# A change to a kernel

A Trainium2 kernel in raw Bass. Each change is traced through the code before it is run; then its result is given, and at the end why.

## The inputs

From the reference program:

~~~python
D_MODEL = 1024
BATCH = 1
SEQ = 1024
DEPTH = 2
N_MIXERS = 2
N_LRU_LAYERS = (DEPTH + N_MIXERS - 1) // N_MIXERS
N_RWKV_LAYERS = DEPTH // N_MIXERS
D_RNN = 1280
LRU_BLOCKS = 10
LRU_BLOCK = D_RNN // LRU_BLOCKS
CONV_WIDTH = 4
LRU_C = 8.0
LRU_MIN_RAD = 0.9
LRU_MAX_RAD = 0.999
RW_HEAD = 64
RW_HEADS = D_MODEL // RW_HEAD
LORA_DECAY = 64
LORA_AAA = 64
LORA_MV = 32
LORA_GATE = 160
N_SHIFT_MIX = 6
RW_GN_EPS = 64e-5
D_FF = ((8 * D_MODEL // 3 + 255) // 256) * 256
D_PLE = 256
RMS_EPS = 1e-6
_first_inputs = first_inputs
_narrow_inputs = first_inputs
DEPTH_2 = 1
D_MIX = D_MODEL
D_SSM = D_MIX // 2
D_ATTN = D_MIX // 2
SSM_GROUP_CH = 16
SSM_GROUPS = D_SSM // SSM_GROUP_CH
SSM_STATE = 64
HEAD_DIM = 64
N_HEADS = D_ATTN // HEAD_DIM
KV_HEADS = 2
Q_PER_KV = N_HEADS // KV_HEADS
WINDOW = 128
BLOCK = 128
EPS = 1e-6
SPLIT_SIZES = (D_SSM, D_SSM, N_HEADS * HEAD_DIM, KV_HEADS * HEAD_DIM, KV_HEADS * HEAD_DIM, D_ATTN)
D_IN = sum(SPLIT_SIZES)
def setup_inputs(seed=0):
    out = dict(first_inputs(seed))
    for name, value in second_inputs(seed + 1).items():
        if name != "x":
            out[name + "_2"] = value
    return out
def setup_inputs(seed=0):
    import zlib
    import numpy as np
    out = dict(_drawn_inputs(seed))
    spreads = {}
    factors = {'ssm_b_glu_2': 8.0, 'attn_sinks_2': 3.68, 'pl_b_gate_2': 8.0}
    for name, (base, spread) in spreads.items():
        noise = np.random.default_rng([zlib.crc32(name.encode()), seed]).standard_normal(out[name].shape)
        drawn = base * np.exp(spread * noise) if base else spread * noise
        out[name] = jnp.asarray(drawn.astype(out[name].dtype))
    for name, factor in factors.items():
        out[name] = (out[name] * factor).astype(out[name].dtype)
    return out
~~~

## The kernel

This version passes the check below. Parts that the changes do not touch are left out, as marked.

~~~python
from contextlib import ExitStack
import concourse.bass as bass
import numpy as np
from concourse import mybir
F32 = mybir.dt.float32
F32R = mybir.dt.float32r
BF16 = mybir.dt.bfloat16
ACT = mybir.ActivationFunctionType
ALU = mybir.AluOpType
AXX = mybir.AxisListType.X
P = 128
T = 1024
D = 1024
KD = D // P
HALF = 512
NT = T // P
# ... lines 17 to 21 left out
RMS_EPS = 1e-6
# ... lines 23 to 38 left out
STREAM = [("hawk_in", 20, 1024, 1280), ("hawk_out", 8, 1280, 1280)]
# ... lines 40 to 51 left out
        self.sem = ctx.enter_context(nc.semaphore(name))
        self.base = 0
class Chain:
    def __init__(self, ctx, nc, name):
        self.sem = ctx.enter_context(nc.semaphore(name))
        self.at = 0
    def link(self, eng, ins):
        ins.then_inc(self.sem, 1)
        self.at = self.at + 1
        eng.wait_ge(self.sem, self.at)
    def enter(self, i, per, first=0):
        self.base = self.at
        self.at = i * per + (self.base - first * per)
    def leave(self, per, times):
        self.at = self.base + per * times
class Shared:
    pass
def col(g, name, i=0):
    c = VCOL[name]
    return g.vec[:, bass.ds(c + i, 1)] if not isinstance(i, int) else g.vec[:, c + i:c + i + 1]
def load_blocks(sp, g, k, q):
    name, n, *width = STREAM[k]
    first = g.first_block[k]
# ... lines 75 to 79 left out
    first = g.first_block[k]
# ... lines 81 to 89 left out
def stream_phase(sp, pool, nc, g, k):
    pairs = STREAM[k][1] // 2
# ... lines 92 to 97 left out
def keep_busy(nc, g, b, n):
    rows = g.ident[:].bitcast(BF16).rearrange("p (o s) -> p o s", o=1).broadcast_to([P, 2, 2 * P])
    for _ in range(n):
        nc.tensor.matmul(g.ps[:, b, :], g.ident[:, 0:P // 2].bitcast(BF16), rows, start=True, stop=True)
def product(nc, g, s, units, xh, xl, acc, at=0, ready=None, start=True, stop=True):
    for kt in range(units):
# ... lines 104 to 111 left out
def paired(pe, nc, g, first, units, xh, xl, acc, tail=None, between=None, lead=0):
# ... lines 113 to 115 left out
    for kt in range(units):
# ... lines 117 to 125 left out
def alone(pe, nc, g, first, units, xh, xl, acc, lead=0, at=0, between=None, last_at=None):
# ... lines 127 to 134 left out
def banks(g, b):
    return g.ps[:, b:b + 2, :]
def flat(ap):
    return ap.rearrange("p a b -> p (a b)")
def norm_act(act, nc, g, src, tmp, summed=False, between=None):
    if not summed:
        for kt in range(KD):
            if kt >= 2:
                act.wait_ge(g.sq_used.sem, g.sq_used.base + kt - 1)
            act.wait_ge(g.src_loaded[kt].sem, 16)
            nc.scalar.activation(tmp.sq[:, kt % 2, :], src[:, kt, :], ACT.Square).then_inc(g.sq_ready.sem, 1)
    act.wait_ge(g.ms_ready.sem, g.ms_ready.base + 1)
    nc.scalar.activation(tmp.root[:], tmp.ms[:], ACT.Sqrt).then_inc(g.root_ready.sem, 1)
    if between is not None:
        between()
    act.wait_ge(g.bc_done.sem, g.bc_done.base + 1)
    nc.scalar.activation(tmp.rstd[:], flat(banks(g, 6)), ACT.Copy).then_inc(g.rstd_ready.sem, 1)
def norm_dve(dve, nc, g, tmp, summed=False):
    if not summed:
        for kt in range(KD):
            dve.wait_ge(g.sq_ready.sem, g.sq_ready.base + kt + 1)
            if kt == 0:
                ins = nc.vector.tensor_copy(g.sumsq[:], tmp.sq[:, 0, :])
            else:
                dve.wait_ge(g.sq_used.sem, g.sq_used.base + kt)
                ins = nc.vector.tensor_tensor(g.sumsq[:], g.sumsq[:], tmp.sq[:, kt % 2, :], ALU.add)
            ins.then_inc(g.sq_used.sem, 1)
    dve.wait_ge(g.ss_done.sem, g.ss_done.base + 1)
    nc.vector.tensor_scalar(tmp.ms[:], g.ps[:, 6, 0:NT], 1.0 / D, RMS_EPS, ALU.mult, ALU.add).then_inc(g.ms_ready.sem, 1)
    dve.wait_ge(g.root_ready.sem, g.root_ready.base + 1)
    g.chain_dve.link(dve, nc.vector.reciprocal(tmp.inv[:], tmp.root[:]))
    for j in range(NT):
        ins = nc.vector.tensor_scalar(tmp.diag[:, j, :], g.ident[:], tmp.inv[:, j:j + 1], None, ALU.mult)
    ins.then_inc(g.diag_ready.sem, 1)
def norm_pe(pe, nc, g, tmp):
    sums_pe(pe, nc, g)
    spread_pe(pe, nc, g, tmp)
# ... lines 172 to 174 left out
        ins = nc.tensor.matmul(g.ps[:, 6, j:j + 1], g.sumsq[:, j * P:(j + 1) * P], g.ones[:, 0:1], start=True, stop=True)
# ... lines 176 to 180 left out
    for hf in (0, 1):
        ins = nc.tensor.matmul(g.ps[:, 6 + hf, :], g.ones[:], flat(tmp.diag[:, 4 * hf:4 * hf + 4, :]), start=True, stop=True)
    ins.then_inc(g.bc_done.sem, 1)
def norm_advance(g):
    for s, n in ((g.sq_ready, KD), (g.sq_used, KD), (g.ms_ready, 1), (g.root_ready, 1), (g.ss_done, 1),
                 (g.diag_ready, 1), (g.bc_done, 1), (g.rstd_ready, 1)):
        s.base += n
def norm_temps(ctx, nc, g):
    t = Shared()
    t.sq = ctx.enter_context(nc.sbuf_tensor(g.name("sq"), [P, 2, T], F32))
    small = ctx.enter_context(nc.sbuf_tensor(g.name("norm_small"), [P, 3 * NT], F32))
    norm_views(t, g, small)
    return t
def norm_views(t, g, small):
    t.ms, t.root, t.inv = (small[:, n * NT:(n + 1) * NT] for n in range(3))
    t.rstd = t.sq[:, 0, :]
    t.diag = g.sumsq[:].rearrange("p (j q) -> p j q", j=NT)
    t.xn = (t.sq[:, 1, :], g.sumsq[:])
def normed_dve(dve, nc, g, gain, tmp, xh, xl, summed=False, between=None):
# ... lines 200 to 203 left out
    def lo(kt):
        dve.wait_ge(g.xhi_ready.sem, g.xhi_ready.base + kt + 1)
        nc.vector.tensor_tensor(xl[:, kt, :], tmp.xn[kt % 2], xh[:, kt, :].bitcast(F32), ALU.subtract).then_inc(g.x_split.sem, 1)
    for kt in range(KD):
# ... lines 208 to 213 left out
def normed_act(act, nc, g, tmp, xh, summed=False, between=None):
    norm_act(act, nc, g, g.h, tmp, summed, between)
    for kt in range(KD):
# ... lines 217 to 223 left out
def deferred_act(act, nc, g, gain, tmp, xh, between=None):
    for kt in range(KD):
# ... lines 226 to 234 left out
    for kt in range(KD):
# ... lines 236 to 256 left out
    for kt in range(KD):
# ... lines 258 to 260 left out
def last_blocks_dve(dve, nc, g, sq, rows, add, before=0):
    for kt in range(KD):
# ... lines 263 to 272 left out
        ins = nc.vector.tensor_scalar(tmp.diag[:, j, :], g.ident[:], tmp.inv[:, j:j + 1], None, ALU.mult)
# ... lines 274 to 277 left out
        for hf in (0, 1):
            last = nc.tensor.matmul(acc[:, hf, :], w[:, s, c:c + P], x[:, hf, :], start=start and n == 0, stop=stop and n == 2)
    return last
def carry_wait(nc, g):
    nc.scalar.activation(g.gap[:, 1:2], g.ones[:, 0:1], ACT.Copy)
def clear_sum(dve, nc, g):
    g.chain_dve.link(dve, nc.vector.memset(g.sumsq[:], 0.0))
def sum_square(dve, nc, g, q, s, sq, before=0):
    dve.wait_ge(g.sq_used.sem, q * 2 + (g.sq_used.base + before + s))
    dve.wait_ge(g.sq_ready.sem, q * 2 + (g.sq_ready.base + before + s + 1))
    nc.vector.tensor_tensor(g.sumsq[:], g.sumsq[:], sq[:, s, :], ALU.add).then_inc(g.sq_used.sem, 1)
def split_dve(dve, nc, g, src, xh, xl, n):
    for kt in range(n):
# ... lines 291 to 293 left out
    for kt in range(n):
# ... lines 295 to 297 left out
def split_pair(ctx, nc, g, n):
    hi = ctx.enter_context(nc.sbuf_tensor(g.name("xh"), [P, n, T], F32R))
    lo = ctx.enter_context(nc.sbuf_tensor(g.name("xl"), [P, n, T], F32R))
    return hi, lo
def dense_pe(pe, nc, g, k, units, xh, xl, lead, rest, together=False):
    first = g.first_block[k]
    pairs = STREAM[k][1] // 2
# ... lines 305 to 309 left out
        paired(pe, nc, g, first, units, xh, xl, (banks(g, 0), banks(g, 2)), lead=lead)
    else:
        alone(pe, nc, g, first, units, xh, xl, banks(g, 0), lead=lead).then_inc(g.block_done.sem, 1)
# ... lines 313 to 317 left out
def hawk(nc, g):
    with ExitStack() as ctx:
        prod = ctx.enter_context(nc.sbuf_tensor("lru_prod", [P, KR, T], F32))
# ... lines 321 to 326 left out
def rwkv(nc, g):
    with ExitStack() as ctx:
        nxt = ctx.enter_context(nc.sbuf_tensor("rw_next", [P, 10, T], F32))
        small = ctx.enter_context(nc.sbuf_tensor("rw_small", [P, KD + NC], F32))
# ... lines 331 to 336 left out
        ple(nc, g, block, m, 1, total=True)
# ... lines 338 to 343 left out
    m.stage = placed(nc, g, "ffn_stage", [P, 2, T], 120)
    m.eh, m.el = (placed(nc, g, n, [P, 3, HALF], 128 + 6 * k, F32R) for k, n in enumerate(("ffn_wh", "ffn_wl")))
    m.wsum = placed(nc, g, "ffn_wsum", [P, 2, HALF], 140)
    m.tmp = Shared()
    m.tmp.sq = placed(nc, g, "sq", [P, 2, T], 144)
    norm_views(m.tmp, g, placed(nc, g, "norm_small", [P, 3 * NT], 152))
    operands = lambda even, odd, sums: {B11: even[:, 0], T4_: even[:, 1], B21: odd[:, 0], B22: odd[:, 1], T2_: sums[:, 0], T3_: sums[:, 1], T1_: sums[:, 2]}
    m.hi, m.lo = operands(m.xh_even, m.xh_odd, m.xh_sums), operands(m.xl_even, m.xl_odd, m.xl_sums)
# ... lines 352 to 354 left out
    m.ffn_rows.hi, m.ffn_rows.lo = ([(even, odd)[kt % 2][:, :, kt // 2, :] for kt in range(KD)] for even, odd in ((m.xh_even, m.xh_odd), (m.xl_even, m.xl_odd)))
# ... lines 356 to 358 left out
    m.ple_rows.hi, m.ple_rows.lo = [m.tile_hi[i] for i in free], [m.tile_lo[i] for i in free]
    m.ph, m.pl = (placed(nc, g, n, [P, 2, T], 112 + 8 * k, F32R) for k, n in enumerate(("ple_ph", "ple_pl")))
    m.pt = placed(nc, g, "ple_pt", [P, 2, T], 128)
    m.ple_rstd = placed(nc, g, "ple_rstd", [P, T], 136)
    m.sg = placed(nc, g, "ple_sg", [P, 2, T], 64)
    m.gained = placed(nc, g, "ple_gained", [P, 2, T], 72)
    m.gt = placed(nc, g, "ple_gt", [P, T], 88)
    m.gained_sum = placed(nc, g, "ple_gained_sum", [P, T], 92)
    return m
def hawk_in(nc, g, prod):
    k = g.phase["hawk_in"]
    first = g.first_block[k]
    ch = g.chain_dve
    with ExitStack() as ctx:
        xh, xl = split_pair(ctx, nc, g, KD)
        sb = lambda name, shape, dt=F32: ctx.enter_context(nc.sbuf_tensor(g.name(name), shape, dt))
# ... lines 375 to 380 left out
        tmp = Shared()
        tmp.sq = buf[:, 0:2, :]
        small = sb("lru_small", [P, 3 * NT + 8 * KR])
        norm_views(tmp, g, small)
        rstd = prod[:, KR - 1, :]
# ... lines 386 to 515 left out
        for s_, n in ((g.lam_abs, 1), (g.lam_exp, 1), (g.sp_ready, 1), (g.hhi_ready, KR), (g.sg_ready, KR), (g.xhi_ready, KD),
                      (g.x_split, KD), (g.xc_ready, KR), (g.rch_ready, KR), (g.rc_split, KR), (g.r_ready, KR),
                      (g.gates_read, KR), (g.a_ready, KR), (g.q_ready, KR), (g.root2_ready, KR), (g.prod_ready, KR)):
# ... lines 519 to 521 left out
    first = g.first_block[k]
    xh, xl = (placed(nc, g, n, [P, KR, T], 64 + 40 * at, F32R) for at, n in enumerate(("hawk_xh", "hawk_xl")))
    m.ffn_rows.after = KR
# ... lines 525 to 550 left out
    first = g.first_block[k]
    att = placed(nc, g, "rw_att", [P, KD, T], 0)
    xh, xl = (placed(nc, g, n, [P, KD, T], 64 + 32 * at, F32R) for at, n in enumerate(("rw_o_xh", "rw_o_xl")))
    m.ffn_rows.after = KD
    @block.sync
    def _(sp):
        for kt in range(KD):
# ... lines 558 to 578 left out
def add_to_h(dve, nc, g, first, s, q, acc=0):
    dve.wait_ge(g.block_done.sem, q * 2 + (first + s + 1))
    ht = g.h[:, q * 2 + s, :] if isinstance(q, int) else flat(g.h[:, bass.ds(q * 2 + s, 1), :])
# ... lines 582 to 588 left out
def ffn(nc, g, block, mem, layer):
    k_in = g.phase[f"ffn_in{layer}"]
    first = g.first_block[k_in]
# ... lines 592 to 596 left out
    rows, nxt = mem.ffn_rows, mem.ple_rows
    eh, el, wsum, part, stage, tmp = mem.eh, mem.el, mem.wsum, mem.part, mem.stage, mem.tmp
    nxt.after = KD + 2
    rstd = [tmp.rstd[:, hf * HALF:(hf + 1) * HALF] for hf in (0, 1)]
    sg, hid = tmp.sq[:, 1, :], g.sumsq[:]
# ... lines 602 to 673 left out
    def _(pool):
        def add(out, a, b, op):
            nc.gpsimd.tensor_tensor(out, a, b, op).then_inc(g.weight_sum.sem, 1)
        def low(m, n):
            hi, lo = slot(n)
# ... lines 679 to 708 left out
    def _(pe):
        def combined(m, n, acc, ready=None):
            hi, lo = slot(n)
# ... lines 712 to 745 left out
        for kt in range(KD):
# ... lines 747 to 753 left out
        for kt in range(KD):
# ... lines 755 to 870 left out
    def _(dve):
        ch = g.chain_dve
        def gained(out, kt, part, less):
# ... lines 874 to 901 left out
        def gate(m, hf, factor):
            if hf == 0:
                dve.wait_ge(g.product_done.sem, prods(m, A12))
                dve.wait_ge(g.half_ready.sem, m * 2 + (g.half_ready.base - 1))
                nc.vector.tensor_tensor(gated[0], acc[A12], t1, ALU.add).then_inc(g.gate_sum.sem, 1)
            else:
                dve.wait_ge(g.product_done.sem, prods(m, S4_))
                dve.wait_ge(g.fourth_part.sem, m + g.fourth_part.base)
                nc.vector.tensor_tensor(gated[1], acc[S4_], u2, ALU.add).then_inc(g.gate_sum.sem, 1)
            dve.wait_ge(g.gate_sum.sem, m * 2 + (g.gate_sum.base + hf + 1))
            nc.vector.tensor_tensor(gated[hf], gated[hf], factor[hf], ALU.mult).then_inc(g.gate_part.sem, 1)
# ... lines 913 to 946 left out
        dve.wait_ge(g.rstd_ready.sem, g.rstd_ready.base + 1)
        dve.wait_ge(g.block_done.sem, first + 1)
        nc.vector.tensor_tensor(sg, flat(banks(g, 0)), tmp.rstd, ALU.mult).then_inc(g.gate_part.sem, 2)
# ... lines 950 to 955 left out
        nc.vector.tensor_tensor(sg, sg, tmp.rstd, ALU.mult).then_inc(g.gate_done.sem, 2)
        dve.wait_ge(g.gate_done.sem, g.gate_done.base + 2)
        dve.wait_ge(g.block_done.sem, first + 2)
        nc.vector.tensor_tensor(hid, flat(banks(g, 2)), sg, ALU.mult).then_inc(g.half_ready.sem, 2)
# ... lines 960 to 1003 left out
        with dve.Fori(1, KD // 2 - 1) as q:
# ... lines 1005 to 1013 left out
        for n in (0, 1):
            dve.wait_ge(g.xhi_ready.sem, g.xhi_ready.base + KD + n + 1)
            nc.vector.tensor_tensor(mem.pl[:, n, :], mem.pt[:, n, :], mem.ph[:, n, :].bitcast(F32), ALU.subtract).then_inc(g.x_split.sem, 1)
        with dve.Fori(0, KD // 2) as q:
# ... lines 1018 to 1021 left out
        last_blocks_dve(dve, nc, g, tmp.sq, nxt, lambda kt: add_to_h(dve, nc, g, first_out[2], kt % 2, kt // 2), KD)
    norm_advance(g)
    for s_, n in ((g.xhi_ready, KD), (g.x_split, KD), (g.row_scaled, KD // 2), (g.t_raw, KD), (g.t_high, 16), (g.t_low, 16),
# ... lines 1025 to 1029 left out
        s_.base += n
def ple(nc, g, block, mem, layer, total=False):
    k = g.phase[f"ple{layer}"]
    first = g.first_block[k]
    rows, tmp, ph, pl = mem.ple_rows, mem.tmp, mem.ph, mem.pl
    rstd, sg, gt, gained, gained_sum = mem.ple_rstd[:], mem.sg, mem.gt[:], mem.gained, mem.gained_sum
# ... lines 1036 to 1042 left out
    def _(pe):
        def gate(s, kt, acc):
            return unit(nc, g, s, kt, rows.hi[kt], rows.lo[kt], acc, kt == 0, kt == KD - 1)
        def embedding(s, acc):
            return product(nc, g, s, 2, ph, pl, acc, at=KD)
        pe.wait_ge(g.w_split.sem, first + 1)
        pe.wait_ge(g.acc_free.sem, first - 1)
        for kt in range(KD):
# ... lines 1051 to 1053 left out
            gate(0, kt, banks(g, 0))
        pe.wait_ge(g.acc_free.sem, first)
        embedding(0, banks(g, 2)).then_inc(g.block_done.sem, 1)
        spread_pe(pe, nc, g, tmp)
        pe.wait_ge(g.w_split.sem, first + 2)
        for kt in range(KD):
# ... lines 1060 to 1075 stand in the diff
            for n, src in enumerate((g.sumsq, gained_sum)):
                for j in range(NT):
                    last = nc.tensor.matmul(g.ps[:, 6, n * NT + j:n * NT + j + 1], src[:, j * P:(j + 1) * P], g.ones[:, 0:1], start=True, stop=True)
            last.then_inc(g.totals_done.sem, 1)
    @block.scalar
    def _(act):
        act.wait_ge(g.ms_ready.sem, g.ms_ready.base + 1)
# ... lines 1083 to 1098 stand in the diff
        diag_dve(dve, nc, g, tmp)
        dve.wait_ge(g.rstd_ready.sem, g.rstd_ready.base + 1)
# ... lines 1101 to 1131 stand in the diff
RW_W, RW_A, RW_G, RW_R, RW_K, RW_V = range(6)
DECAY = -float(np.exp(-0.5))
LEVELS = (2, 4, 8, 16)
# ... lines 1135 to 1154 left out
LORAS = [("rw_w", 1, ACT.Tanh, "w0", RW_W), ("rw_a", 1, ACT.Copy, "a0", RW_A), ("rw_g", 2, ACT.Sigmoid, None, RW_G)]
# ... lines 1156 to 1163 left out
def rw_mixes(nc, g, nxt, small):
    with ExitStack() as ctx:
        sb = lambda name, shape, dt=F32: ctx.enter_context(nc.sbuf_tensor(g.name(name), shape, dt))
        xn = nxt[:].rearrange("p n t -> p (n t)")[:, 10 * T - KD * (1 + T):].rearrange("p (k t) -> p k t", k=KD)
# ... lines 1168 to 1172 left out
        stage = sb("rw_stage", [P, 2, T])
# ... lines 1174 to 1176 left out
        reset, tiny, norm_eps = core_constants(g)
        by_chunk = lambda ap: ap.rearrange("p (c t) -> p c t", c=NC)
        halves = lambda ap: ap.rearrange("p (a b) -> p a b", a=2)
# ... lines 1180 to 1188 stand in the diff
        nth_hidden = lambda n: SPLIT_AT[NL] + AHEAD if n == NL else SPLIT_AT[n + 1] - 1
        low_count = lambda i, kt: g.x_split.base + nth(i, kt) + 1
        hidden_low_count = lambda n: g.x_split.base + nth_hidden(n) + 1
        stored = lambda i, q: 64 * i + 16 * q
        with nc.Block(no_gpsimd_drain=True) as block:
            @block.sync
            def _(sp):
                def load(name, q, s):
                    k = g.phase[name]
                    sp.wait_ge(g.w_split.sem, g.first_block[k] + 2 * q + s - 1)
                    sp.dma_start(g.wraw[:, s, 0:STREAM[k][2 + s]], g.wdram[name][s][q]).then_inc(g.w_loaded[s].sem, 16)
                def store(i, ms):
                    for m in ms:
                        sp.wait_ge(g.lora_read.sem, g.lora_read.base + i * KD + m + 1)
                        sp.dma_start(g.rw_dram[LORAS[i][4], m % 2][m // 2], stage[:, m % 2, :]).then_inc(g.kept[m % 2].sem, 16)
# ... lines 1204 to 1236 left out
            def _(pe):
# ... lines 1238 to 1257 left out
                def hidden(i):
                    parts = LORAS[i][1]
                    pe.wait_ge(g.w_split.sem, first_of(i) + 2 * parts)
# ... lines 1261 to 1263 left out
                    down(i, 0, kt)
                def head_sum(src, b):
# ... lines 1266 to 1273 stand in the diff
                    pe.wait_ge(g.x_split.sem, low_count(0, kt))
                    down(0, 0, kt)
                    keep_busy(nc, g, 3, 4)
                for i in (0, 1):
                    keep_busy(nc, g, 3, 16)
                    hidden(i)
                    up(i, 0)
                    up(i, 1)
                    pe.wait_ge(g.w_split.sem, first_of(i + 1) + 1)
# ... lines 1283 to 1287 left out
                pe.wait_ge(g.w_split.sem, first_of(2) + 2)
# ... lines 1289 to 1291 left out
                keep_busy(nc, g, 7, 12)
# ... lines 1293 to 1295 left out
                keep_busy(nc, g, 3, 14)
                for i in (3, 4, 5):
                    first = first_of(i)
                    def block(q, s):
                        pe.wait_ge(g.w_split.sem, q * 2 + (first + s + 1))
                        pe.wait_ge(g.acc_free.sem, q * 2 + (first + s - 1))
                        return product(nc, g, s, KD, xh, xl, banks(g, 2 * s))
                    pe.wait_ge(g.w_split.sem, first + 1)
# ... lines 1304 to 1307 left out
                    if i < 5:
                        with pe.Fori(1, KD // 2 - 1) as q:
# ... lines 1310 to 1322 left out
                    pe.wait_ge(g.w_split.sem, first + KD)
# ... lines 1324 to 1328 left out
                keep_busy(nc, g, KEY_BANK, 16)
            @block.scalar
            def _(act):
                def shifted(i, kt):
                    if i == 0:
                        act.wait_ge(g.rows_normed.sem, g.rows_normed.base + kt + 1)
# ... lines 1335 to 1338 left out
                    nc.scalar.activation(mix[kt % 3], xn[:, kt, 0:T], ACT.Copy, scale=coef[:, 0, MIXES[i], kt:kt + 1]).then_inc(g.shifted.sem, 1)
# ... lines 1340 to 1344 left out
                def keep(i, q, s):
                    first = first_of(i)
                    act.wait_ge(g.block_done.sem, q * 2 + (first + s + 1))
                    act.wait_ge(g.kept[s].sem, q * 16 + (g.kept[s].base + stored(i, 0)))
                    nc.scalar.activation(stage[:, s, :], flat(banks(g, 2 * s)), ACT.Copy).then_inc(g.acc_free.sem, 1)
# ... lines 1350 to 1356 stand in the diff
                    act.wait_ge(g.block_done.sem, first + s + 1)
                    if n:
                        act.wait_ge(g.x_split.sem, hidden_low_count(n - 1))
                    if n == NL:
                        act.wait_ge(g.kept[1].sem, g.kept[1].base + stored(2, 0))
                    nc.scalar.activation(hid[n], flat(banks(g, 2 * s)), func).then_inc(g.acc_free.sem, 1)
# ... lines 1363 to 1365 left out
                def output(i, m):
# ... lines 1367 to 1375 left out
                    if bias:
                        nc.scalar.activation(stage[:, s, :], flat(out), ACT.Sigmoid, bias=col(g, bias, m)).then_inc(g.lora_read.sem, 1)
                    else:
                        nc.scalar.activation(stage[:, s, :], flat(out), ACT.Copy).then_inc(g.lora_read.sem, 1)
# ... lines 1380 to 1416 left out
                for i in (3, 4, 5):
                    if i < 5:
                        with act.Fori(0, KD // 2 - 1) as q:
# ... lines 1420 to 1431 left out
                    else:
# ... lines 1433 to 1435 left out
                        nc.scalar.activation(kk, kx, ACT.Copy, scale=col(g, "k_k", 0))
                        nc.scalar.activation(t1, kx, ACT.Square, scale=col(g, "k_k", 0)).then_inc(g.kksq_ready.sem, 1)
                        act.wait_ge(g.scanned.sem, g.scanned.base + 1)
                        nc.scalar.activation(e1, c, ACT.Exp, scale=DECAY)
                        nc.scalar.activation(e2, c, ACT.Exp, scale=-DECAY).then_inc(g.risen.sem, 1)
# ... lines 1441 to 1444 left out
                        nc.scalar.activation(c, a, ACT.Identity, scale=col(g, "k_a", 0), bias=k_rest[:, 0:1]).then_inc(g.blend_ready.sem, 1)
                        nc.scalar.activation(sw, sw, ACT.Exp, scale=DECAY).then_inc(g.exp_ready.sem, 1)
                        keep(i, 1, 1)
                        act.wait_ge(g.kksum_done.sem, g.kksum_done.base + 1)
                        nc.scalar.activation(key_rates, key_rates, ACT.Ln, scale=float(HD), bias=tiny).then_inc(g.kklog_ready.sem, 1)
                        act.wait_ge(g.kklog_ready.sem, g.kklog_ready.base + 1)
                        nc.scalar.activation(key_rates, key_rates, ACT.Exp, scale=-0.5).then_inc(g.kkinv_ready.sem, 1)
                        with act.Fori(2, KD // 2) as q:
# ... lines 1453 to 1455 left out
            def _(dve):
                ch = g.chain_dve
                gain = g.vec[:, VCOL["norm_mix1"]:VCOL["norm_mix1"] + KD].rearrange("p (o k) -> p o k", o=1).broadcast_to([P, 6, KD])
                mu = g.vec[:, VCOL["mu0"]:VCOL["mu0"] + 6 * KD].rearrange("p (o k) -> p o k", o=6)
                nc.vector.memset(xn[:, :, 0:1], 0.0)
                ch.link(dve, nc.vector.tensor_tensor(coef[:, 0], mu, gain, ALU.mult))
                nc.vector.tensor_tensor(coef[:, 1], gain, coef[:, 0], ALU.subtract)
                nc.vector.memset(tiny, 1e-37)
                nc.vector.memset(norm_eps, GN_EPS)
# ... lines 1465 to 1475 stand in the diff
                def hidden_low(n):
                    dve.wait_ge(g.xhi_ready.sem, g.xhi_ready.base + nth_hidden(n) + 1)
                    nc.vector.tensor_tensor(ll[:, n % 2, :], hid[n], lh[:, n % 2, :].bitcast(F32), ALU.subtract).then_inc(g.x_split.sem, 1)
                row(0)
                row(1)
                for i, n in enumerate(MIXES):
                    for kt in range(KD):
                        dve.wait_ge(g.shifted.sem, g.shifted.base + i * KD + kt + 1)
                        nc.vector.scalar_tensor_tensor(mix[kt % 3], xn[:, kt, 1:1 + T], coef[:, 1, n, kt:kt + 1], mix[kt % 3],
# ... lines 1485 to 1502 left out
                nc.vector.scalar_tensor_tensor(c, r, col(g, "r_k", 0), kx, ALU.mult, ALU.mult).then_inc(g.rk_ready.sem, 1)
                dve.wait_ge(g.kkinv_ready.sem, g.kkinv_ready.base + 1)
# ... lines 1505 to 1511 stand in the diff
                      (g.mask_loaded, 16)):
            s_.base += n
def rw_core(nc, g, nxt, small):
    with ExitStack() as ctx:
        sb = lambda name, shape, dt=F32: ctx.enter_context(nc.sbuf_tensor(g.name(name), shape, dt))
# ... lines 1517 to 1523 left out
        Nlow, Nc = (by_tile(level[:, 0, n * HALF:(n + 1) * HALF]) for n in (0, 1))
        Nm = by_tile(level[:, 1, :])
        GU = level[:].rearrange("p h (j s) -> p h j s", j=NT)
        inv = sb("rw_inverse", [P, 6, HALF])
        D, DTc = (by_tile(inv[:, n, :]) for n in (0, 1))
        X, DT = (by_tile(inv[:, n:n + 2, :].rearrange("p a b -> p (a b)")) for n in (2, 4))
# ... lines 1530 to 1534 left out
        at, bt, kt, rt = (now[:, n, :] for n in range(4))
        y1, ht, y2 = (end[:, n, :] for n in range(3))
        bonus = [end[:, n, :] for n in (3, 4)]
        gg = g.sumsq[:]
# ... lines 1539 to 1551 left out
        block_bank = lambda b: g.ps[:, b, 0:HALF // 2].rearrange("p (j s) -> p j s", j=NT)
        twice = lambda ap: ap.rearrange("p j (o s) -> p j o s", o=1).broadcast_to([P, NT, 2, BLK])
        halved = lambda ap: ap.rearrange("p j (a s) -> p j a s", a=2)
        quarters = [slice(n * BLK, (n + 1) * BLK) for n in range(4)]
        bank = lambda b: g.ps[:, b, :].rearrange("p (j s) -> p j s", j=NT)
        pair = lambda b: g.ps[:, b:b + 2, :].rearrange("p c (j s) -> p c j s", j=NT)
        both = lambda b: g.ps[:, b:b + 2, :].rearrange("p h (j s) -> p (h j) s", j=NT)
# ... lines 1559 to 1570 left out
        with nc.Block(no_gpsimd_drain=True) as block:
            @block.sync
            def _(sp):
# ... lines 1574 to 1582 left out
                def gate(m):
                    if m:
                        sp.wait_ge(g.att_stored.sem, g.att_stored.base + 16 * m)
                    sp.dma_start(gg, g.rw_tile[RW_G][m]).then_inc(g.gate_loaded.sem, 16)
# ... lines 1587 to 2120 left out
NH = 8
WIN = 2 * P
MASKED = -1e30
U_, Q_, KEY_, VAL_, ZS_, ZA_ = 0, 4, 8, 9, 10, 14
NPROJ = 18
# ... lines 2126 to 2141 left out
        rows, at, cols = key
        first = at.start if isinstance(at, slice) else at
# ... lines 2144 to 2146 left out
def second_block(nc, g):
    with ExitStack() as ctx:
        low = ctx.enter_context(nc.sbuf_tensor("b2_low", [P, KD, T], F32))
        with ExitStack() as mid:
            proj = Slots(low, mid.enter_context(nc.sbuf_tensor("b2_high", [P, NPROJ - KD, T], F32)))
# ... lines 2152 to 2161 left out
def b2_in(nc, g, proj, t):
    k = g.phase["b2_in"]
    first = g.first_block[k]
    with ExitStack() as ctx:
        xh, xl = split_pair(ctx, nc, g, KD)
        gains = ctx.enter_context(nc.sbuf_tensor(g.name("b2_gains"), [P, KD], F32))
        small = ctx.enter_context(nc.sbuf_tensor(g.name("b2_small"), [P, 6, NT], F32))
        ms, root, inv1, ms2, inv2, inv = (small[:, n, :] for n in range(6))
        diag = g.sumsq[:].rearrange("p (j q) -> p j q", j=NT)
        diag1 = proj[:, NPROJ - 1, :].rearrange("p (j q) -> p j q", j=NT)
        rstd, rstd1 = g.sumsq[:], proj[:, NPROJ - 2, :]
        ch = g.chain_dve
        with nc.Block(no_gpsimd_drain=True) as block:
# ... lines 2175 to 2224 left out
            def _(dve):
# ... lines 2226 to 2229 left out
                def lo(kt):
# ... lines 2231 to 2258 left out
                        nc.vector.scalar_tensor_tensor(g.h[:, kt, :], g.h[:, kt, :], col(g, "norm_final", kt), rstd1, ALU.mult, ALU.mult).then_inc(g.rows_normed.sem, 1)
# ... lines 2260 to 2279 left out
def attention(nc, g, proj, t):
    with ExitStack() as ctx:
        sb = lambda name, shape, dt=F32: ctx.enter_context(nc.sbuf_tensor(g.name(name), shape, dt))
# ... lines 2283 to 2286 left out
        diag = sb("at_diag", [P, NH, P])
# ... lines 2288 to 2450 left out
    link = lambda ins: ch.link(dve, ins)
# ... lines 2452 to 2464 left out
def s5_small(ctx, nc, g, t):
    sb = lambda name, shape, dt=F32: ctx.enter_context(nc.sbuf_tensor(g.name(name), shape, dt))
# ... lines 2467 to 2472 left out
def s5_buffers(ctx, nc, g, t):
    sb = lambda name, shape, dt=F32: ctx.enter_context(nc.sbuf_tensor(g.name(name), shape, dt))
# ... lines 2475 to 2479 left out
    t.kt = sb("s5_kernel", [P, HALF])
# ... lines 2481 to 2485 left out
    link = lambda ins: g.chain_dve.link(dve, ins)
# ... lines 2487 to 2493 left out
    link = lambda ins: g.chain_dve.link(dve, ins)
# ... lines 2495 to 2505 left out
    link = lambda ins: g.chain_dve.link(dve, ins)
# ... lines 2507 to 2518 left out
        ins = nc.vector.tensor_tensor(out, t.t0, t.den, ALU.mult)
# ... lines 2520 to 2523 left out
    link = lambda ins: g.chain_dve.link(dve, ins)
# ... lines 2525 to 2531 left out
        ins = nc.vector.tensor_tensor(split(t.bb[:, part, :]), t0, t1, op)
# ... lines 2533 to 2537 left out
    link = lambda ins: g.chain_pool.link(pool, ins)
# ... lines 2539 to 2542 left out
        ins = nc.gpsimd.tensor_copy(split(t.lamb[:, part, :]), wide(x))
# ... lines 2544 to 2554 left out
        ins = nc.gpsimd.tensor_tensor(t.ct[:, e + 1, 1].rearrange("p s c -> p (s c)"), p0[:, 1, :], p1[:, 0, :], ALU.subtract)
# ... lines 2556 to 2570 left out
    link = lambda ins: g.chain_pool.link(pool, ins)
# ... lines 2572 to 2589 left out
def s5(nc, g, proj, t):
    with ExitStack() as ctx:
        sb = lambda name, shape, dt=F32: ctx.enter_context(nc.sbuf_tensor(g.name(name), shape, dt))
# ... lines 2593 to 2699 left out
def glu(nc, g, proj):
    k = g.phase["glu"]
    first = g.first_block[k]
    n = 4
    with ExitStack() as ctx:
        xh, xl = split_pair(ctx, nc, g, n)
        sg = ctx.enter_context(nc.sbuf_tensor(g.name("glu_sg"), [P, T], F32))
# ... lines 2707 to 2735 left out
def b2_out(nc, g, proj):
    k = g.phase["b2_out"]
    first = g.first_block[k]
    src = proj[:, ZS_:ZS_ + KD, :]
    sq = proj[:, KEY_:KEY_ + 2, :]
# ... lines 2741 to 2772 left out
def post(nc, g, proj):
    k = g.phase["pl"]
    first = g.first_block[k]
    with ExitStack() as ctx:
        sb = lambda name, shape, dt=F32: ctx.enter_context(nc.sbuf_tensor(g.name(name), shape, dt))
        xh, xl = split_pair(ctx, nc, g, KD)
        ph, pl = split_pair(ctx, nc, g, 2)
        pt = sb("pt", [P, 2, T])
        sg = pt
        tmp = Shared()
        small = sb("post_small", [P, 3 * NT])
        tmp.sq = sb("post_rows", [P, 2, T])
        norm_views(tmp, g, small)
        rstd, gt = tmp.sq[:, 0, :], tmp.sq[:, 1, :]
        with nc.Block(no_gpsimd_drain=True) as block:
# ... lines 2788 to 2838 left out
            def _(dve):
# ... lines 2840 to 2844 left out
                def lo(kt):
# ... lines 2846 to 2853 left out
                with dve.Fori(0, KD // 2) as q:
                    g.chain_dve.enter(q, 2)
                    for s in (0, 1):
                        dve.wait_ge(g.sg_ready.sem, q * 2 + (g.sg_ready.base + s + 1))
                        g.chain_dve.link(dve, nc.vector.tensor_tensor(gt, flat(banks(g, 4 * s + 2)), sg[:, s, :], ALU.mult))
                        ht = flat(g.h[:, bass.ds(q * 2 + s, 1), :])
# ... lines 2860 to 2895 left out
def make_signals(ctx, nc, g):
# ... lines 2897 to 2901 left out
    g.w_split = signal("w_split")
    g.block_done = signal("block_done")
    g.acc_free = signal("acc_free")
# ... lines 2905 to 2909 left out
    g.rows_normed = signal("rows_normed")
    g.h_added = signal("h_added")
    g.rows_scaled = signal("rows_scaled")
    g.gate_scaled = signal("gate_scaled")
    g.gained_ready = signal("gained_ready")
    g.gained_used = signal("gained_used")
# ... lines 2916 to 3029 left out
    g.lamt_done = signal("lamt_done")
    g.lamt_read = signal("lamt_read")
    g.ct_ready = signal("ct_ready")
# ... lines 3033 to 3058 left out
    g.half_ready = g.lamb_ready
    g.hidden_stored = g.bias_loaded
# ... lines 3061 to 3066 stand in the diff
    with ExitStack() as ctx:
        g = Shared()
        make_signals(ctx, nc, g)
# ... lines 3070 to 3083 left out
        g.phase = {ph[0]: n for n, ph in enumerate(STREAM)}
        g.first_block, at = [], 2
        for ph in STREAM:
            g.first_block.append(at)
            at += ph[1]
        g.w_loaded = [Signal(ctx, nc, f"w_loaded{s}") for s in (0, 1)]
        g.kept = [Signal(ctx, nc, f"kept{s}") for s in (0, 1)]
        g.chain_dve = Chain(ctx, nc, "dve_chain")
# ... lines 3092 to 3095 left out
        g.whi = ctx.enter_context(nc.sbuf_tensor("whi", [P, 2, WMAX], F32R))
        g.wlo = ctx.enter_context(nc.sbuf_tensor("wlo", [P, 2, WMAX], F32R))
        g.sumsq = ctx.enter_context(nc.sbuf_tensor("sum_of_squares", [P, T], F32))
        g.vec = ctx.enter_context(nc.sbuf_tensor("vectors", [P, NV], F32))
        g.ident = ctx.enter_context(nc.sbuf_tensor("ident", [P, P], F32))
        g.ones = ctx.enter_context(nc.sbuf_tensor("ones", [P, P], F32))
        g.count_start = ctx.enter_context(nc.sbuf_tensor("count_start", [P, 3], F32))
        g.ps = ctx.enter_context(nc.psum_tensor("ps", [P, 8, HALF], F32))
# ... lines 3104 to 3117 left out
def _weights(i):
    w = {}
    def pairs(name, a):
# ... lines 3121 to 3199 left out
~~~

## The check

Each version is built for the chip and then run in the instruction-level simulator with its race detector on. The run must end, and the outputs must be finite and agree with the reference within bounds. A version can fail by a data race, a semaphore race, a deadlock, NaN or inf, wrong values, a read of memory that it has not written, or a refusal by the build. The simulator fills memory that was never written with NaN and refuses most reads of bytes that still belong to an earlier tile. The race detector takes semaphore waits and drains, with what follows from them, as order. Queue order serves between TensorE's matmuls and transposes, except in the row-tile case below; on another engine it does not order a compute instruction's write after an earlier compute instruction's read, whatever the distance. It also counts as data races, when nothing orders them, two engines on one PSUM bank and 32-partition quadrant, reads included; two matmuls from different row tiles of one tiling mode into one bank and quadrant; and two Pool instructions in which different Q7 cores both read or both write the same 16 partitions, the cores being counted from each operand's start partition. A wait on an engine's compute instruction covers its earlier compute instructions. Most reads of SBUF or PSUM bytes last written under another tensor's name are refused, padding included.

## Change 1, to the kernel above

~~~diff
--- before.py
+++ after.py
@@ -1060,16 +1060,48 @@
             gate(1, kt, banks(g, 4))
         pe.wait_ge(g.rstd_ready.sem, g.rstd_ready.base + 1)
         embedding(1, banks(g, 6)).then_inc(g.block_done.sem, 1)
-        with pe.Fori(1, KD // 2) as q:
+        def whole_block(q, s):
+            pe.wait_ge(g.w_split.sem, q * 2 + (first + s + 1))
+            pe.wait_ge(g.acc_free.sem, q * 2 + (first + s - 1))
+            for kt in range(KD):
+                gate(s, kt, banks(g, 4 * s))
+            embedding(s, banks(g, 4 * s + 2)).then_inc(g.block_done.sem, 1)
+        def half_unit(kt, hi, lo, bank, hf, start, stop):
+            for n, (w, x) in enumerate(((g.whi, hi), (g.whi, lo), (g.wlo, hi))):
+                last = nc.tensor.matmul(g.ps[:, bank + hf, :], w[:, 1, kt * P:(kt + 1) * P], x, start=start and n == 0, stop=stop and n == 2)
+            return last
+        def half_sums(hf):
+            pe.wait_ge(g.sq_used.sem, g.sq_used.base + 2 * KD + hf)
+            for j in range(4 * hf, 4 * hf + 4):
+                last = nc.tensor.matmul(g.ps[:, 0, j:j + 1], g.sumsq[:, j * P:(j + 1) * P], g.ones[:, 0:1], start=True, stop=True)
+            last.then_inc(g.ss_done.sem, 1)
+        def half_spread(hf):
+            pe.wait_ge(g.diag_ready.sem, g.diag_ready.base + 2 + hf)
+            nc.tensor.matmul(g.ps[:, 2 + hf, :], g.ones[:], flat(tmp.diag[:, 4 * hf:4 * hf + 4, :]), start=True, stop=True).then_inc(g.bc_done.sem, 1)
+        with pe.Fori(1, KD // 2 - (0 if total else 1)) as q:
             for s in (0, 1):
-                pe.wait_ge(g.w_split.sem, q * 2 + (first + s + 1))
-                pe.wait_ge(g.acc_free.sem, q * 2 + (first + s - 1))
+                whole_block(q, s)
+        if not total:
+            whole_block(KD // 2 - 1, 0)
+            pe.wait_ge(g.w_split.sem, first + KD)
+            pe.wait_ge(g.acc_free.sem, first + KD - 2)
+            for hf in (0, 1):
+                cut = slice(hf * HALF, (hf + 1) * HALF)
                 for kt in range(KD):
-                    gate(s, kt, banks(g, 4 * s))
-                embedding(s, banks(g, 4 * s + 2)).then_inc(g.block_done.sem, 1)
-        pe.wait_ge(g.acc_free.sem, first + KD - 1)
-        keep_busy(nc, g, 0, 26)
+                    last = half_unit(kt, rows.hi[kt][:, hf, :], rows.lo[kt][:, hf, :], 4, hf, kt == 0, kt == KD - 1)
+                last.then_inc(g.tail_gate.sem, 1)
+                if hf:
+                    pe.wait_ge(g.acc_free.sem, first + KD - 1)
+                    half_sums(0)
+                for e in (0, 1):
+                    last = half_unit(KD + e, ph[:, e, cut], pl[:, e, cut], 6, hf, e == 0, e == 1)
+                last.then_inc((g.block_done if hf else g.tail_given).sem, 1)
+            half_sums(1)
+            half_spread(0)
+            half_spread(1)
         if total:
+            pe.wait_ge(g.acc_free.sem, first + KD - 1)
+            keep_busy(nc, g, 0, 26)
             pe.wait_ge(g.acc_free.sem, first + KD)
             pe.wait_ge(g.sq_used.sem, g.sq_used.base + 2 * KD)
             pe.wait_ge(g.gained_used.sem, g.gained_used.base + KD)
@@ -1083,16 +1115,31 @@
         nc.scalar.activation(tmp.root, tmp.ms, ACT.Sqrt).then_inc(g.root_ready.sem, 1)
         act.wait_ge(g.bc_done.sem, g.bc_done.base + 1)
         nc.scalar.activation(rstd, flat(banks(g, 6)), ACT.Copy).then_inc(g.rstd_ready.sem, 1)
-        with act.Fori(0, KD // 2) as q:
+        def whole_block(q, s):
+            act.wait_ge(g.gate_scaled.sem, q * 2 + (g.gate_scaled.base + s + 1))
+            nc.scalar.activation(sg[:, s, :], sg[:, s, :], ACT.Sigmoid).then_inc(g.sg_ready.sem, 1)
+            act.wait_ge(g.acc_free.sem, q * 2 + (first + s + 1))
+            carry_wait(nc, g)
+            ht = flat(g.h[:, bass.ds(q * 2 + s, 1), :])
+            nc.scalar.activation(tmp.sq[:, s, :], ht, ACT.Square).then_inc(g.sq_ready.sem, 1)
+            if total:
+                nc.scalar.activation(gained[:, s, :], ht, ACT.Square, scale=col(g, "norm_final", q * 2 + s)).then_inc(g.gained_ready.sem, 1)
+        with act.Fori(0, KD // 2 - (0 if total else 1)) as q:
             for s in (0, 1):
-                act.wait_ge(g.gate_scaled.sem, q * 2 + (g.gate_scaled.base + s + 1))
-                nc.scalar.activation(sg[:, s, :], sg[:, s, :], ACT.Sigmoid).then_inc(g.sg_ready.sem, 1)
-                act.wait_ge(g.acc_free.sem, q * 2 + (first + s + 1))
-                carry_wait(nc, g)
-                ht = flat(g.h[:, bass.ds(q * 2 + s, 1), :])
-                nc.scalar.activation(tmp.sq[:, s, :], ht, ACT.Square).then_inc(g.sq_ready.sem, 1)
-                if total:
-                    nc.scalar.activation(gained[:, s, :], ht, ACT.Square, scale=col(g, "norm_final", q * 2 + s)).then_inc(g.gained_ready.sem, 1)
+                whole_block(q, s)
+        if not total:
+            whole_block(KD // 2 - 1, 0)
+            for hf in (0, 1):
+                cut, few = slice(hf * HALF, (hf + 1) * HALF), slice(4 * hf, 4 * hf + 4)
+                act.wait_ge(g.gate_scaled.sem, g.gate_scaled.base + KD + hf)
+                nc.scalar.activation(sg[:, 1, cut], sg[:, 1, cut], ACT.Sigmoid).then_inc(g.sg_ready.sem, 1)
+                if hf:
+                    act.wait_ge(g.acc_free.sem, first + KD)
+                else:
+                    act.wait_ge(g.tail_added.sem, g.tail_added.base + 1)
+                nc.scalar.activation(tmp.sq[:, 1, cut], g.h[:, KD - 1, cut], ACT.Square).then_inc(g.sq_ready.sem, 1)
+                act.wait_ge(g.ms_ready.sem, g.ms_ready.base + 2 + hf)
+                nc.scalar.activation(tmp.root[:, few], tmp.ms[:, few], ACT.Sqrt).then_inc(g.root_ready.sem, 1)
     @block.vector
     def _(dve):
         stats_dve(dve, nc, g, tmp)
@@ -1101,31 +1148,77 @@
         if total:
             g.chain_dve.link(dve, nc.vector.memset(gained_sum[:], 0.0))
         clear_sum(dve, nc, g)
-        with dve.Fori(0, KD // 2) as q:
+        def whole_block(q, s):
+            dve.wait_ge(g.block_done.sem, q * 2 + (first + s + 1))
+            dve.wait_ge(g.acc_free.sem, q * 2 + (first + s))
+            nc.vector.tensor_tensor(sg[:, s, :], flat(banks(g, 4 * s)), rstd, ALU.mult).then_inc(g.gate_scaled.sem, 1)
+            dve.wait_ge(g.sg_ready.sem, q * 2 + (g.sg_ready.base + s + 1))
+            g.chain_dve.link(dve, nc.vector.tensor_tensor(gt, flat(banks(g, 4 * s + 2)), sg[:, s, :], ALU.mult))
+            ht = flat(g.h[:, bass.ds(q * 2 + s, 1), :])
+            nc.vector.tensor_tensor(ht, gt, ht, ALU.add).then_inc(g.acc_free.sem, 1)
+            sum_square(dve, nc, g, q, s, tmp.sq, KD)
+            if total:
+                dve.wait_ge(g.gained_used.sem, q * 2 + (g.gained_used.base + s))
+                dve.wait_ge(g.gained_ready.sem, q * 2 + (g.gained_ready.base + s + 1))
+                nc.vector.tensor_tensor(gained_sum[:], gained_sum[:], gained[:, s, :], ALU.add).then_inc(g.gained_used.sem, 1)
+        pairs = KD // 2 - (0 if total else 1)
+        with dve.Fori(0, pairs) as q:
             g.chain_dve.enter(q, 2)
             for s in (0, 1):
-                dve.wait_ge(g.block_done.sem, q * 2 + (first + s + 1))
-                dve.wait_ge(g.acc_free.sem, q * 2 + (first + s))
-                nc.vector.tensor_tensor(sg[:, s, :], flat(banks(g, 4 * s)), rstd, ALU.mult).then_inc(g.gate_scaled.sem, 1)
-                dve.wait_ge(g.sg_ready.sem, q * 2 + (g.sg_ready.base + s + 1))
-                g.chain_dve.link(dve, nc.vector.tensor_tensor(gt, flat(banks(g, 4 * s + 2)), sg[:, s, :], ALU.mult))
-                ht = flat(g.h[:, bass.ds(q * 2 + s, 1), :])
-                nc.vector.tensor_tensor(ht, gt, ht, ALU.add).then_inc(g.acc_free.sem, 1)
-                sum_square(dve, nc, g, q, s, tmp.sq, KD)
-                if total:
-                    dve.wait_ge(g.gained_used.sem, q * 2 + (g.gained_used.base + s))
-                    dve.wait_ge(g.gained_ready.sem, q * 2 + (g.gained_ready.base + s + 1))
-                    nc.vector.tensor_tensor(gained_sum[:], gained_sum[:], gained[:, s, :], ALU.add).then_inc(g.gained_used.sem, 1)
-            g.chain_dve.leave(2, KD // 2)
+                whole_block(q, s)
+            g.chain_dve.leave(2, pairs)
+        cut = lambda hf: slice(hf * HALF, (hf + 1) * HALF)
+        few = lambda hf: slice(4 * hf, 4 * hf + 4)
+        def tail_scale(hf):
+            dve.wait_ge(g.tail_gate.sem, g.tail_gate.base + hf + 1)
+            nc.vector.tensor_tensor(sg[:, 1, cut(hf)], g.ps[:, 4 + hf, :], rstd[:, cut(hf)], ALU.mult).then_inc(g.gate_scaled.sem, 1)
+        def tail_add(hf):
+            if hf:
+                dve.wait_ge(g.block_done.sem, first + KD)
+            else:
+                dve.wait_ge(g.tail_given.sem, g.tail_given.base + 1)
+            dve.wait_ge(g.sg_ready.sem, g.sg_ready.base + KD + hf)
+            g.chain_dve.link(dve, nc.vector.tensor_tensor(gt[:, cut(hf)], g.ps[:, 6 + hf, :], sg[:, 1, cut(hf)], ALU.mult))
+            ht = g.h[:, KD - 1, cut(hf)]
+            nc.vector.tensor_tensor(ht, gt[:, cut(hf)], ht, ALU.add).then_inc((g.acc_free if hf else g.tail_added).sem, 1)
+        def tail_square(hf):
+            dve.wait_ge(g.sq_used.sem, g.sq_used.base + 2 * KD + hf - 1)
+            dve.wait_ge(g.sq_ready.sem, g.sq_ready.base + 2 * KD + hf)
+            nc.vector.tensor_tensor(g.sumsq[:, cut(hf)], g.sumsq[:, cut(hf)], tmp.sq[:, 1, cut(hf)], ALU.add).then_inc(g.sq_used.sem, 1)
+        def tail_mean(hf):
+            dve.wait_ge(g.ss_done.sem, g.ss_done.base + 2 + hf)
+            nc.vector.tensor_scalar(tmp.ms[:, few(hf)], g.ps[:, 0, few(hf)], 1.0 / D, RMS_EPS, ALU.mult, ALU.add).then_inc(g.ms_ready.sem, 1)
+        def tail_diag(hf):
+            dve.wait_ge(g.root_ready.sem, g.root_ready.base + 2 + hf)
+            g.chain_dve.link(dve, nc.vector.reciprocal(tmp.inv[:, few(hf)], tmp.root[:, few(hf)]))
+            for j in range(4 * hf, 4 * hf + 4):
+                ins = nc.vector.tensor_scalar(tmp.diag[:, j, :], g.ident[:], tmp.inv[:, j:j + 1], None, ALU.mult)
+            ins.then_inc(g.diag_ready.sem, 1)
+        if not total:
+            whole_block(KD // 2 - 1, 0)
+            tail_scale(0)
+            tail_add(0)
+            tail_square(0)
+            tail_scale(1)
+            tail_mean(0)
+            tail_add(1)
+            tail_diag(0)
+            tail_square(1)
+            tail_mean(1)
+            tail_diag(1)
     norm_advance(g)
     g.xhi_ready.base += KD + 2
     g.x_split.base += KD + 2
+    g.p_loaded.base += 16
     g.sg_ready.base += KD
     g.gate_scaled.base += KD
-    g.p_loaded.base += 16
     if total:
         g.gained_ready.base += KD
         g.gained_used.base += KD
+    else:
+        for s_, n in ((g.sg_ready, 1), (g.gate_scaled, 1), (g.sq_ready, KD + 1), (g.sq_used, KD + 1), (g.ms_ready, 2), (g.root_ready, 2), (g.ss_done, 2),
+                      (g.diag_ready, 2), (g.bc_done, 2), (g.tail_gate, 2), (g.tail_given, 1), (g.tail_added, 1)):
+            s_.base += n
 HD = 64
 CH = 64
 NC = T // CH
@@ -1180,9 +1273,6 @@
         KEY_BANK, BONUS_BANK = 4, 6
         key_rates = banks(g, KEY_BANK)
         hid = [g.sumsq[:], g.sumsq[:], g.sumsq[:], stage[:, 1, :]]
-        tmp = Shared()
-        tmp.sq = stage
-        norm_views(tmp, g, sb("norm_small", [P, 3 * NT]))
         first_of = lambda i: g.first_block[g.phase[(LORAS + DENSE)[i][0]]]
         mixed_count = lambda i, kt: g.xn_ready.base + i * KD + kt + 1
         nth = lambda i, kt: SPLIT_AT[i] + kt + (1 if i == NL and kt >= AHEAD else 0)
@@ -1266,8 +1356,7 @@
                     for hf in (0, 1):
                         last = nc.tensor.matmul(g.ps[:, b + hf, :], head_mean[:], src[:, hf * HALF:(hf + 1) * HALF], start=True, stop=True)
                     return last
-                norm_pe(pe, nc, g, tmp)
-                keep_busy(nc, g, 0, 40)
+                keep_busy(nc, g, 0, 18)
                 pe.wait_ge(g.w_split.sem, first_of(0) + 1)
                 pe.wait_ge(g.acc_free.sem, first_of(0) - 1)
                 for kt in range(KD):
@@ -1350,7 +1439,6 @@
                     act.wait_ge(g.acc_free.sem, q * 2 + (first + s + 1))
                     kept = DENSE[i - NL][1]
                     act.dma_start(g.rw_dram[kept, s][q], stage[:, s, :]).then_inc(g.kept[s].sem, 16)
-                norm_act(act, nc, g, g.h, tmp, summed=True)
                 def hidden_layer(n, s, func):
                     i = min(n, 2)
                     first = first_of(i)
@@ -1465,11 +1553,10 @@
                 nc.vector.tensor_scalar(k_rest, g.vec[:, VCOL["k_a"]:VCOL["k_a"] + KD], -1.0, 1.0, ALU.mult, ALU.add).then_inc(g.rest_ready.sem, 1)
                 ch.link(dve, nc.vector.memset(reset, 1.0))
                 ch.link(dve, nc.vector.memset(by_chunk(reset)[:, :, 0:1], 0.0))
-                norm_dve(dve, nc, g, tmp, summed=True)
-                dve.wait_ge(g.rstd_ready.sem, g.rstd_ready.base + 1)
+                dve.wait_ge(g.bc_done.sem, g.bc_done.base)
                 def row(kt):
                     if kt < KD:
-                        nc.vector.tensor_tensor(xn[:, kt, 1:1 + T], g.h[:, kt, :], tmp.rstd, ALU.mult).then_inc(g.rows_normed.sem, 1)
+                        nc.vector.tensor_tensor(xn[:, kt, 1:1 + T], g.h[:, kt, :], flat(banks(g, 2)), ALU.mult).then_inc(g.rows_normed.sem, 1)
                 def low(i, kt):
                     dve.wait_ge(g.xhi_ready.sem, g.xhi_ready.base + nth(i, kt) + 1)
                     nc.vector.tensor_tensor(xl[:, kt, :], mix[kt % 3], xh[:, kt, :].bitcast(F32), ALU.subtract).then_inc(g.x_split.sem, 1)
@@ -1505,7 +1592,6 @@
                 nc.vector.scalar_tensor_tensor(halves(kk), key_rates, 1e12, halves(kk), ALU.min, ALU.mult).then_inc(g.unit_ready.sem, 1)
                 dve.wait_ge(g.unit_ready.sem, g.unit_ready.base + 1)
                 nc.vector.tensor_tensor(a, a, kk, ALU.mult)
-        norm_advance(g)
         for s_, n in ((g.xn_ready, 6 * KD), (g.shifted, 6 * KD), (g.xhi_ready, SPLIT_AT[-1]), (g.x_split, SPLIT_AT[-1]),
                       (g.lora_done, NL * (KD - 1)), (g.lora_read, NL * KD), (g.kept[0], stored(6, 0)), (g.kept[1], stored(6, 0)),
                       (g.source_read, 4 * (KD - 1)), (g.rows_normed, KD),
@@ -3061,6 +3147,9 @@
     g.tile_loaded = [g.bc_loaded, g.bu_read, g.rot_ready]
     g.tile_high = g.lamt_done
     g.tile_low = g.lamt_read
+    g.tail_gate = g.lamt_done
+    g.tail_given = g.lamt_read
+    g.tail_added = g.ct_ready
     g.tile_used = g.ct_ready
     g.quarters_loaded = [g.kt_done, g.turn_ready]
 def build(nc, x_dram, p_dram, vec_dram, const, wdram, out_dram):
~~~

### Trace

1. The diff, hunk by hunk.
- `ple` PE: the pair loop stops one pair early when not `total`. Block 6 runs whole, and block 7 runs as halves into banks 4/5 and 6/7. `half_sums` writes bank 0 and `half_spread` writes banks 2/3. Semaphores raised are `tail_gate`, `tail_given`, `block_done`, `ss_done`, `bc_done`.
- `ple` ACT: the same split; sigmoid, square and sqrt by halves.
- `ple` DVE: the same split; `tail_scale/add/square/mean/diag` on `sg[:,1]`, `gt`, `h`, `sumsq`, `ms`, `inv`.
- Bases: additions for not `total`.
- `rw_mixes`: `tmp` and its small tensor go, and `norm_pe`, `norm_act`, `norm_dve` and `norm_advance` go. `keep_busy(0, 40)` becomes 18. `row` reads `flat(banks(g, 2))`.
- `make_signals`: three aliases on `lamt_done`, `lamt_read`, `ct_ready`.

2. Block counts in the tail, KD = 8. DVE block i, up to block 6, waits `acc_free` at `first+i` and raises it to `first+i+1`. PE enters block 7 at `acc_free >= first+6`, so block 5, the last reader of banks 4 to 7, is done. `half_sums(0)` writes bank 0 after `acc_free >= first+7`, when block 6 has released banks 0 to 3. Closed.

3. Square counts. Block 6 leaves `sq_used` at base+15. `tail_square(0)` waits 2·8+0−1 = 15 and makes 16; `half_sums(0)` waits 16. `tail_square(1)` waits 16 and makes 17; `half_sums(1)` waits 17. `sq_ready` is 15 after block 6, then 16 and 17 from ACT, and DVE waits for 16 and 17. The base rises by KD + (KD+1) = 17. These agree.

4. Other counts. `gate_scaled` is 7 after block 6, then 8 and 9; ACT waits 8 and 9. `sg_ready` likewise, and the bases rise by 9. `ms_ready`, `root_ready`, `ss_done`, `diag_ready` and `bc_done` stand at base+1 after the first norm, then 2 and 3. The waits are `2 + hf`, and the advance is 1+2. `tail_gate` takes 2, `tail_given` 1, `tail_added` 1, each as advanced.

5. Can the tail deadlock? DVE runs scale0, add0, square0, scale1, mean0, add1, diag0, square1, mean1, diag1.
- scale0 needs the PE half 0 gate. ACT then gives sigmoid 0. add0 also needs `tail_given`. ACT squares, and DVE adds.
- scale1 needs the half 1 gate, which PE issues before `half_sums(0)`.
- mean0 needs `half_sums(0)`, freed by square0. ACT's sqrt 0 needs mean0, and sigmoid 1 follows it.
- add1 needs sigmoid 1 and the half 1 embedding, which PE issues after `half_sums(0)`.
- square1, mean1 and diag1 follow. No cycle.

6. Does `tail_add(0)` write `gt` over block 6's unfinished read? The reader is the add that raises `acc_free` to first+7. ACT waited for `q * 2 + (first + s + 1)` = first+7 before block 6's square, and `sum_square` waited for that square on DVE. The write is ordered. `sq[:,1,cut]` is rewritten by ACT after a wait on `tail_added` or `acc_free`, both later on DVE than block 5's sum. Closed.

7. Does `tmp.diag`, a view of `g.sumsq`, clobber sums in use? `tail_diag(0)` writes columns 0 to 511 after `tail_mean(0)` waited for `ss_done`, so `half_sums(0)` had read them. `half_sums(1)` and `tail_square(1)` touch only columns 512 to 1023. `tail_diag(1)` follows `tail_mean(1)`, which waits base+3. Closed.

8. Bank overlaps inside the tail. Bank 0: DVE's mean0 reads columns 0 to 3, and PE's `half_sums(1)` writes the bank only after `sq_used` 17, raised on DVE after mean0. mean1 waits for `ss_done` 3. The later `keep_busy(nc, g, 0, 18)` follows `half_spread(1)`, which waited for diag1, past mean1. Half gates and embeddings alternate 4/5 and 6/7, and DVE reads the other one or waits first. Each half group starts with `start` in its own bank, so no accumulation bits are lost.

9. Bases at `rw_mixes`: `bc_done` base advanced by 3, and DVE waits `g.bc_done.base`, which both spreads satisfy. The banks 2/3 contents are complete for the first `row`. One PSUM input per VectorE instruction is legal.

10. How long must banks 2/3 live? The old `row` read `tmp.rstd` in SBUF. The new one reads `flat(banks(g, 2))`, banks 2 and 3, for each kt from 0 to 7. Does PE leave both alone until row 7? In the first phase PE runs, per kt:
`pe.wait_ge(g.x_split.sem, low_count(0, kt))`, `down(0, 0, kt)`, `keep_busy(nc, g, 3, 4)`.
`keep_busy` with b = 3 writes `g.ps[:, 3, :]`, 2·256 = 512 columns, with 128 bf16 stationary columns, so all of bank 3 in all four quadrants.

11. Which rows are done when that starts? At kt = 0 PE needs only `low(0, 0)` on DVE. DVE prints `row(0)` and `row(1)`, then a loop over MIXES and kt. The other row calls are in left-out lines. `if kt < KD` in `row` shows an argument that runs past 7, as a look-ahead from inside the kt loop would give. The mix buffers are three (`mix[kt % 3]`), so mix 3 must follow the use of mix 0 by `low(0, 0)`. Rows fed ahead by about two put rows 4 to 7 after `low(0, 0)` has let PE go.

12. Does anything hold PE back at kt = 0? Its printed waits are `w_split`, `acc_free` at `first_of(0) - 1`, and `x_split`. None names `rows_normed` or waits for row 7. So the bank 3 matmuls and the DVE reads of bank 3 by the later rows have no order between them. The removed copy to `rstd` was what allowed bank 3 as a dummy target. The Trainium skill's PSUM page says TensorE writing and VectorE reading one bank and quadrant collide, and that the hardware does not arbitrate.

13. The values break too: after the first `keep_busy(3, 4)`, columns 512 to 1023 of the spread factor hold products of the identity's bit halves, so the second half of later rows would be wrong. The race is met first.

14. Remaining places. The aliases name signals already made, with bases kept in step. The removed `norm_advance` goes with the removed waits. `hid` and `stage` no longer serve a norm, which removes accesses.

15. Weighing: the tail in `ple` closes in counts, banks and order. The one fault is bank 3, still a dummy-matmul target while DVE reads it as the norm factor. The exact position of the later row calls is unseen, and the guard in `row` and the three mix buffers point to rows after `low(0, 0)`. The forecast is a data race on PSUM bank 3, with wrong values behind it.

Verdict before the run: it fails with a data race (chance of passing: 5 in 100).

### Result

The version failed with a data race.

~~~text
PsumBankConflict: PSUM bank conflict (core 0): PE WRITE(ps) and the earlier DVE READ(ps) both use PSUM bank 3, partitions 0-31, and nothing orders them: the earlier instruction is DVE instruction #683 and engine PE is only synchronized with DVE instructions through #681.
Prior Instruction I-6899 : DVE TensorTensor out=[dt.float32@rw_next_set+6141:[[10240, 128], [1, 1024]]] in=[dt.float32@h_set+4096:[[8192, 128], [1, 1024]], dt.float32@ps_set+1024:[[4096, 128], [1, 1024]]] op=AluOpType.mult  update:S[rows_normed]++1
Current Instruction I-4795 :  PE Matmult out=[dt.float32@ps_set+1536:[[4096, 128], [1, 512]]] in=[dt.bfloat16@ident_set:[[256, 128], [0, 2], [1, 256]], dt.bfloat16@ident_set:[[256, 128], [1, 128]]] start_tensor_calc=True stop_tensor_calc=True tile_size=(128, 128) tile_position=(0, 0) 
~~~

## Trying a fix

Steps 10 to 12 found this fault. Offset 1536 is bank 3, written by `keep_busy(nc, g, 3, 4)`; h_set+4096 makes DVE #683 `row(4)`, while PE is synchronized only through #681. The dummy target needs a bank outside 2 and 3, which hold the factor.

~~~diff
--- before.py
+++ after.py
@@ -1363,5 +1363,5 @@
                     pe.wait_ge(g.x_split.sem, low_count(0, kt))
                     down(0, 0, kt)
-                    keep_busy(nc, g, 3, 4)
+                    keep_busy(nc, g, 7, 4)
                 for i in (0, 1):
                     keep_busy(nc, g, 3, 16)
~~~

Bank 7 was last read by `tail_add(1)`, which precedes the diag that PE awaited. The later bank 3 fillers follow `low_count(0, 7)`, hence row 7. `down(0, 0, kt)` likely accumulates in banks 0 and 1, and the `up` products come later in PE's queue. The risk is a left-out use of bank 7 in this loop, or a fault hidden behind the first. A pass is likely. Chance of passing: 82 in 100.

The patched version passed the check.

The pass confirms that bank 3 as dummy target was the fault; the patched version was not run on a chip. The patch cures it: the dummies leave the factor's banks, no wait is added, and no part of the change is given up. That `down(0, 0, kt)` accumulates in banks 0 and 1, and that nothing else uses bank 7 in this loop, rests on left-out lines; the checker raised no objection.

## Why change 1 failed

The deciding rule comes from the message, and the Trainium skill's PSUM page agrees: a TensorE write and a VectorE read in one bank and quadrant that nothing orders are a conflict, and at the same time on the chip they raise an error and can give wrong reads. Before the change the norm put its factor in banks 6 and 7, and `row` read the SBUF copy `tmp.rstd`, so bank 3 was free for dummies. After the change the dummies also overwrite the factor's second half, so a row that reads it later would be wrong on a chip too (not run).

The trace in hindsight. The forecast was right, by the real cause. Steps 10 to 12 decided it: banks 2 and 3 must outlive the rows, and PE writes bank 3 with only `x_split` between. One sentence of step 12 is false: "The removed copy to `rstd` was what allowed bank 3 as a dummy target." The old factor stood in banks 6 and 7, so bank 3 was free with or without the copy; `half_spread`, which writes banks 2 and 3, is what took it. The forecast does not depend on that sentence. Step 11 rested on left-out lines and inferred "rows 4 to 7 after `low(0, 0)`"; the message confirms row 4 unordered and leaves rows 5 to 7 open. The wrong values of step 13 were not run. The later `keep_busy(nc, g, 3, 16)` stays in the patched version, likely ordered by `low_count(0, 7)` behind row 7. The passing run also leaves the `ple` tail of steps 2 to 8 without an objection from the checker.

To carry over. When a copy out of PSUM is removed, or its source moves to another bank, and later instructions read the bank directly, check every TensorE write to that bank, dummy matmuls included, up to the last such read.
